# A change to a kernel

A Trainium2 kernel in Tile for eight cores. Each change is traced through the code before it is run; then its result is given, and at the end why.

## The inputs

From the reference program:

~~~python
D_MODEL = 1024
BATCH = 1
SEQ = 1024
DEPTH = 1
N_META = 16
CHUNK = 128
META_PAD = (-N_META) % CHUNK
RET_HEADS = 8
RET_DK = 64
RET_DV = 128
RET_QK_W = RET_HEADS * RET_DK
RET_V_W = RET_HEADS * RET_DV
MLA_HEADS = 8
MLA_Q_RANK = 384
MLA_KV_RANK = 256
MLA_NOPE = 64
MLA_ROPE = 32
MLA_DV = 64
MLA_QK = MLA_NOPE + MLA_ROPE
D_FF = ((-(-8 * D_MODEL // 3) + 255) // 256) * 256
ROPE_BASE = 10000.0
RMS_EPS = 1e-6
GN_EPS = 1e-5
SPLIT_SIZES = (RET_QK_W, RET_QK_W, RET_V_W, RET_V_W, MLA_Q_RANK, MLA_KV_RANK, MLA_ROPE, D_MODEL, D_MODEL)
SPLIT_IDX = tuple(int(s) for s in np.cumsum(SPLIT_SIZES)[:-1])
D_IN = int(sum(SPLIT_SIZES))
kernel_name = "hybrid_retention_mla_gated_encoder"
_drawn_inputs = setup_float32
def setup_float32(seed: int = 0) -> dict:
    key = jax.random.key(0)
    ks = jax.random.split(key, 24)
    f32 = jnp.float32
    def nrm(k, shape, fan_in):
        return jax.random.normal(k, shape, f32) * (fan_in ** -0.5)
    def gain(k, shape):
        return 1.0 + 0.02 * jax.random.normal(k, shape, f32)
    h_idx = jnp.arange(RET_HEADS, dtype=f32)
    gamma = 1.0 - 2.0 ** (-5.0 - h_idx)
    decay_base = jnp.log(-jnp.log(gamma))
    return {
        'x': jax.random.normal(ks[0], (BATCH, SEQ, D_MODEL), f32),
        'meta_tokens': jax.random.normal(ks[1], (N_META, D_MODEL), f32),
        'norm_mix_w': gain(ks[2], (DEPTH, D_MODEL)),
        'w_in': nrm(ks[3], (DEPTH, D_MODEL, D_IN), D_MODEL),
        'ret_decay_fwd': decay_base[None] + 0.05 * jax.random.normal(ks[4], (DEPTH, RET_HEADS), f32),
        'ret_decay_bwd': decay_base[None] + 0.05 * jax.random.normal(ks[5], (DEPTH, RET_HEADS), f32),
        'ret_gn_w': gain(ks[6], (DEPTH, RET_V_W)),
        'w_ret_out': nrm(ks[7], (DEPTH, RET_V_W, D_MODEL), RET_V_W),
        'mla_q_norm_w': gain(ks[8], (DEPTH, MLA_Q_RANK)),
        'w_uq': nrm(ks[9], (DEPTH, MLA_Q_RANK, MLA_HEADS * MLA_QK), MLA_Q_RANK),
        'mla_kv_norm_w': gain(ks[10], (DEPTH, MLA_KV_RANK)),
        'w_uk': nrm(ks[11], (DEPTH, MLA_KV_RANK, MLA_HEADS * MLA_NOPE), MLA_KV_RANK),
        'w_uv': nrm(ks[12], (DEPTH, MLA_KV_RANK, MLA_HEADS * MLA_DV), MLA_KV_RANK),
        'w_mla_out': nrm(ks[13], (DEPTH, MLA_HEADS * MLA_DV, D_MODEL), MLA_HEADS * MLA_DV),
        'w_o': nrm(ks[14], (DEPTH, D_MODEL, D_MODEL), D_MODEL),
        'norm_ffn_w': gain(ks[15], (DEPTH, D_MODEL)),
        'w_ffn_gate': nrm(ks[16], (DEPTH, D_MODEL, D_FF), D_MODEL),
        'w_ffn_up': nrm(ks[17], (DEPTH, D_MODEL, D_FF), D_MODEL),
        'w_ffn_down': nrm(ks[18], (DEPTH, D_FF, D_MODEL), D_FF),
        'norm_final_w': gain(ks[19], (D_MODEL,)),
    }
def setup_float32(seed=0):
    import zlib
    import numpy as np
    out = dict(_drawn_inputs(seed))
    spreads = {}
    factors = {'norm_mix_w': 3.718,
     'ret_gn_w': 7.971,
     'mla_q_norm_w': 8.0,
     'mla_kv_norm_w': 8.0,
     'norm_ffn_w': 12.805,
     'norm_final_w': 8.057}
    for name, (base, spread) in spreads.items():
        noise = np.random.default_rng([zlib.crc32(name.encode()), seed]).standard_normal(out[name].shape)
        drawn = base * np.exp(spread * noise) if base else spread * noise
        out[name] = __import__('jax').numpy.asarray(drawn.astype(out[name].dtype))
    for name, factor in factors.items():
        out[name] = (out[name] * factor).astype(out[name].dtype)
    return out
def setup_inputs():
    return {k: jnp.asarray(v).astype(jnp.bfloat16) for k, v in setup_float32(0).items()}
~~~

## The kernel

This version passes the check below.

~~~python
from contextlib import ExitStack
import numpy as np
import concourse.bass as bass
from concourse import mybir
F32, BF, FP16 = mybir.dt.float32, mybir.dt.bfloat16, mybir.dt.float16
AF, OP, AX = mybir.ActivationFunctionType, mybir.AluOpType, mybir.AxisListType
GROUP = [list(range(8))]
T, D, FF, NM = 1024, 1024, 2816, 16
SC = 96.0 ** -0.5
def input_shard_spec():
    m = ("core_a", "core_b", "hbm")
    return {
        "x": (None, m, None),
        "w_uq": (None, None, m),
        "w_uk": (None, None, m),
        "w_uv": (None, None, m),
        "ret_decay_fwd": (None, m),
        "ret_decay_bwd": (None, m),
        "ret_gn_w": (None, m),
    }
def rope_table(dim):
    half = dim // 2
    inv = (10000.0 ** (-np.arange(half, dtype=np.float32) / half)).astype(np.float32)
    ang = np.arange(T + NM, dtype=np.float32)[:, None] * inv[None, :]
    c, s = np.cos(ang), np.sin(ang)
    return np.stack([c, c], 1), np.stack([-s, s], 1)
def constants():
    rc, rs = rope_table(64)
    mc, ms = rope_table(32)
    ret = np.concatenate([rc[:, 0], rs.reshape(-1, 64)], 1)
    mla = np.concatenate([mc.reshape(-1, 32), ms.reshape(-1, 32)], 1)
    p = np.arange(128)
    cols = np.stack([127 - p, p, p + 1, 128 - p, np.maximum(15 - p, 0), 0 * p, 0 * p, 0 * p], 1)
    dec = np.concatenate([p[None] - p[:, None], cols], 1)
    cs = (np.concatenate([mla[16:, 0:32].T, mla[16:, 32:64].T], 0) * SC).astype(np.float16)
    rot = ret[16:].reshape(8, 128, 96).transpose(1, 0, 2).reshape(128, 768)
    rot = np.concatenate([rot, dec], 1).astype(np.float16)
    return ret[:16].astype(np.float16), mla.astype(np.float32), cs, rot
def kernel(tc, ins, outs):
    nc = tc.nc
    E = mybir.EngineType
    with (
        tc.sbuf_pool(name="sb", bufs=1) as sb,
        tc.psum_pool(name="ps", bufs=1) as ps,
        tc.manual_schedule(engines={E.PE, E.Activation, E.DVE, E.Pool, E.SP}),
    ):
        body(tc, nc, sb, ps, ins, outs[0])
def body(tc, nc, sb, ps, ins, out):
    ret_np, mla_np, cs_np, rot_np = constants()
    c_ret = nc.inline_tensor(ret_np, name="c_ret")
    c_mla = nc.inline_tensor(mla_np, name="c_mla")
    c_cs = nc.inline_tensor(cs_np, name="c_cs")
    c_rot = nc.inline_tensor(rot_np, name="c_rot")
    c_id16 = nc.inline_tensor(np.eye(128, dtype=np.float16), name="c_id16")
    w_in = ins["w_in"][0].rearrange("(k p) n -> p k n", p=128)
    SYNC = mybir.DependencyInfo(mybir.DependencyClass.Sync, mybir.DependencyReason.DATA)
    flat = lambda ap: ap.rearrange("p t f -> p (t f)")
    v4 = lambda ap: ap.rearrange("p (b t) -> p b t", t=128)
    big = lambda name: ps.tile([128, 2, 512], F32, name=name, tag="big", bufs=2)
    mm = lambda name: ps.tile([128, 512], F32, name=name, tag="mm", bufs=4)
    tr = lambda name: ps.tile([128, 1024], FP16, name=name, tag="mm", bufs=4)
    half = lambda hf: slice(4 * hf, 4 * hf + 4)
    cols = lambda c: slice(512 * c, 512 * c + 512)
    opened, streams = [], []
    def exchange(shared, sems=1):
        if opened:
            opened.pop().__exit__(None, None, None)
        cm = tc.collective(replica_groups=GROUP, shared_outs=shared, sems=sems, stream=len(streams))
        streams.append(cm)
        cc = cm.__enter__()
        opened.append(cm)
        return cc
    bulk = []
    def load(dst, src, bound=True):
        d = nc.sync.dma_start(out=dst, in_=src)
        if len(bulk) >= 3 and bound:
            tc.add_manual_dep(d.ins, bulk[-3].name, SYNC, reason="bounded prefetch")
        bulk.append(d.ins)
        return d
    def behind(d, trig):
        tc.add_manual_dep(d.ins, trig.ins.name, SYNC, reason="behind the exchange")
        return d
    def small(dst, src, eng):
        return eng.dma_start(out=dst, in_=src, allow_slow_non_contiguous=True)
    vec = lambda v, k: v[0].rearrange("(k p) -> p k", p=128)
    x_meta = sb.tile([16, D], BF, name="x_meta", tag="sA")
    nc.gpsimd.dma_start(out=x_meta[:], in_=ins["meta_tokens"][:, :])
    x_own = sb.tile([128, D], BF, name="x_own")
    nc.sync.dma_start(out=x_own[:], in_=ins["x"][0])
    id16 = sb.tile([128, 128], FP16, name="id16")
    nc.scalar.dma_start(out=id16[:], in_=c_id16[:, :])
    nwr = sb.tile([16, 128], BF, name="nwr")
    for i, key in enumerate(("norm_mix_w", "norm_ffn_w")):
        nc.scalar.dma_start(out=nwr[8 * i:8 * i + 8, :], in_=ins[key][0].rearrange("(k p) -> k p", p=128))
    wh = sb.tile([128, 8, 384], BF, name="wh", tag="wh")
    wc = sb.tile([128, 8, 672], BF, name="wc", tag="W")
    for cs in (slice(384, 672), slice(0, 384)):
        for i in range(2):
            nc.sync.dma_start(out=wc[:, 4 * i:4 * i + 4, cs], in_=w_in[:, 4 * i:4 * i + 4, 3072 + cs.start:3072 + cs.stop])
    ucall = sb.tile([128, 8, D], FP16, name="ucall", tag="U")
    call = sb.tile([128, 8, 768], FP16, name="call", tag="C")
    oall = sb.tile([128, 8, 64], FP16, name="oall")
    yall = sb.tile([128, 8, 128], FP16, name="yall")
    cc0 = exchange([ucall[:], call[:], oall[:], yall[:]], sems=5)
    pid = nc.partition_id()
    mrot_own = sb.tile([128, 64], F32, name="mrot_own")
    small(mrot_own[:], c_mla[bass.ds(pid * 128 + 16, 128), :], nc.gpsimd)
    qkw = sb.tile([128, 6], BF, name="qkw")
    small(qkw[:, 0:3], ins["mla_q_norm_w"][0].rearrange("(p k) -> p k", k=3), nc.sync)
    small(qkw[:, 3:5], ins["mla_kv_norm_w"][0].rearrange("(p k) -> p k", k=2), nc.sync)
    small(qkw[:, 5:6], ins["ret_gn_w"][0].rearrange("(p o) -> p o", o=1), nc.sync)
    wuq = sb.tile([128, 3, 96], BF, name="wuq")
    nc.sync.dma_start(out=wuq[:], in_=ins["w_uq"][0].rearrange("(p k) n -> p k n", k=3))
    wukv = sb.tile([128, 2, 2, 64], BF, name="wukv")
    small(wukv[:, 0], ins["w_uk"][0].rearrange("(p k) n -> p k n", k=2), nc.sync)
    small(wukv[:, 1], ins["w_uv"][0].rearrange("(p k) n -> p k n", k=2), nc.sync)
    def head_weights(parts):
        for off, base, n in parts:
            d = nc.sync.dma_start(out=wh[:, :, off:off + n], in_=w_in[:, :, bass.ds(pid * n + base, n)])
        return d
    head_weights(((0, 0, 64), (64, 512, 64)))
    mrotm = sb.tile([16, 64], F32, name="mrotm")
    nc.sync.dma_start(out=mrotm[:], in_=c_mla[0:16, :])
    qcs = sb.tile([128, T], FP16, name="qcs")
    nc.sync.dma_start(out=qcs[64:128, :], in_=c_cs[:, :])
    nhalf = sb.tile([128, 8], F32, name="nhalf")
    nc.vector.memset(nhalf[:], -0.5)
    ones = sb.tile([128, 128], FP16, name="ones")
    nc.vector.memset(ones[:], 1.0)
    cnat = sb.tile([128, 768], FP16, name="cnat")
    nc.vector.memset(cnat[:, 640:704], 0.0)
    nc.vector.memset(qcs[0:64, :], SC)
    av = sb.tile([128, 9, 65], FP16, name="av")
    nc.vector.memset(av[:, :, 64:65], 1.0)
    ak2 = sb.tile([97, T + NM], FP16, name="ak2")
    nc.vector.memset(ak2[96:97, :], 1.0)
    st = sb.tile([128, 8, 128], F32, name="st", tag="gd")
    nc.vector.memset(st[64:128, 0, :], 0.0)
    cmn = sb.tile([16, 384], FP16, name="cmn")
    nc.vector.memset(cmn[:, 256:320], 0.0)
    def rstd(dst, ms, eps, n=1, p=128):
        tmp = sb.tile([128, 8], F32, name="rtmp", bufs=4)
        nc.vector.tensor_scalar(tmp[:p, :n], ms, 1.0, eps, op0=OP.mult, op1=OP.add)
        return nc.gpsimd.tensor_tensor(dst, tmp[:p, :n], nhalf[:p, :n], op=OP.pow)
    junk = lambda: sb.tile([128, D], BF, name="junk", bufs=1)
    junkv = lambda: sb.tile([128, 512], BF, name="junkv", bufs=1)
    warm = lambda n: [nc.tensor.matmul(pw[:, 0:128], ones[:], ones[:], start=True, stop=True) for _ in range(n)]
    pw = mm("warm")
    warm(34)
    sso = sb.tile([128, 4], F32, name="sso")
    nc.scalar.activation(junk()[:, 0:512], x_own[:, 0:512], AF.Square, scale=1.0 / 32, accum_out=sso[:, 0:1])
    nc.vector.scalar_tensor_tensor(junkv()[:], x_own[:, 512:1024], 1.0 / D, x_own[:, 512:1024], op0=OP.mult, op1=OP.mult, accum_out=sso[:, 1:2])
    nwf = sb.tile([128, 2, 8], F32, name="nwf")
    r_own = sb.tile([128, 2], F32, name="r_own")
    rt = sb.tile([128, 1], F32, name="rt")
    nc.vector.scalar_tensor_tensor(rt[:], sso[:, 0:1], 1e-6, sso[:, 1:2], op0=OP.add, op1=OP.add)
    nc.gpsimd.tensor_tensor(r_own[:, 0:1], rt[:], nhalf[:, 0:1], op=OP.pow)
    nc.tensor.matmul(pw[:, 256:272], nwr[:], id16[0:16, 0:16], start=True, stop=True)
    nc.vector.tensor_copy(nwf[:].rearrange("p a k -> p (a k)"), pw[:, 256:272])
    dg = sb.tile([128, 128], FP16, name="dg", bufs=2)
    nc.vector.tensor_scalar(dg[:], id16[:], r_own[:, 0:1], None, op0=OP.mult)
    uT = sb.tile([128, 8, 128], FP16, name="uT")
    pto = [mm("pt_own0"), mm("pt_own1")]
    for k in range(8):
        nc.tensor.matmul(pto[k // 4][:, 128 * (k % 4):128 * (k % 4) + 128], x_own[:, 128 * k:128 * k + 128], dg[:], start=True, stop=True)
    nc.vector.tensor_tensor(uT[:, 4:8, :], v4(pto[1][:]), nwf[:, 0, 4:8].unsqueeze(2).to_broadcast((128, 4, 128)), op=OP.mult)
    for k in range(4):
        nc.scalar.activation(uT[:, k, :], pto[0][:, 128 * k:128 * k + 128], AF.Copy, scale=nwf[:, 0, k:k + 1])
    nc.scalar.activation(junk()[0:16, :], x_meta[:], AF.Square, scale=1.0 / 32, accum_out=sso[0:16, 3:4])
    def rope(dst, src, cos, sin, shape, eng, dt=F32):
        p, n, h = shape
        a, b = (sb.tile([128, 4 if h == 32 else 1, 2, h], dt, name=f"rope_{i}{h}", bufs=3)[:p, :n] for i in "ab")
        eng.tensor_tensor(a, src, cos, op=OP.mult)
        for i in range(2):
            eng.tensor_tensor(b[:, :, i, :], src[:, :, 1 - i, :], sin[:, :, i, :], op=OP.mult)
        eng.tensor_tensor(dst, a, b, op=OP.add)
    h16 = lambda ap: ap.rearrange("p (n a h) -> p n a h", n=1, a=2)
    pck, pcq = mm("pck"), mm("pcq")
    for k in range(8):
        nc.tensor.matmul(pck[:, 0:288], uT[:, k, :], wc[:, k, 384:672], start=k == 0, stop=k == 7)
    for k in range(8):
        nc.tensor.matmul(pcq[:, 0:384], uT[:, k, :], wc[:, k, 0:384], start=k == 0, stop=k == 7)
    ss = sb.tile([128, 4], F32, name="ss_c")
    rc = sb.tile([128, 4], F32, name="r_c")
    qkwf = sb.tile([128, 6], F32, name="qkwf")
    pack = sb.tile([128, 768], FP16, name="pack")
    nc.scalar.activation(junk()[:, 0:256], pck[:, 0:256], AF.Square, scale=1.0 / 16, accum_out=ss[:, 1:2])
    rstd(rc[:, 1:2], ss[:, 1:2], 1e-6)
    rstd(r_own[0:16, 1:2], sso[0:16, 3:4], 1e-6, p=16)
    rope(h16(cnat[:, 704:736]), h16(pck[:, 256:288]), h16(mrot_own[:, 0:32]), h16(mrot_own[:, 32:64]), (128, 1, 16), nc.vector)
    nc.vector.tensor_copy(cnat[:, 736:768], cnat[:, 704:736])
    pmaj = lambda ap, k: ap.rearrange("p (j k) -> p j k", k=k)
    kmaj = lambda ap, k: ap.rearrange("p (k j) -> p j k", k=k)
    nc.vector.tensor_scalar(kmaj(cnat[:, 384:640], 2), pmaj(pck[:, 0:256], 2), rc[:, 1:2], None, op0=OP.mult)
    nc.scalar.activation(junk()[:, 0:384], pcq[:, 0:384], AF.Square, scale=384.0 ** -0.5, accum_out=ss[:, 0:1])
    ptk, ptq = tr("pt_ck"), tr("pt_cq")
    for j in (3, 4, 5):
        nc.tensor.transpose(ptk[:, 128 * (j % 3):128 * (j % 3) + 128], cnat[:, 128 * j:128 * j + 128], id16[:])
    nc.vector.tensor_copy(pack[:, 384:768], ptk[:, 0:384])
    inc = cc0.remote_dma_broadcast_einops(call[:, :, 384:768], pack[:, 384:768], remote_sem=cc0.sems[0], repeat="R p f -> S p R f")
    rstd(rc[:, 0:1], ss[:, 0:1], 1e-6)
    dgm = sb.tile([16, 16], FP16, name="dgm")
    nc.vector.tensor_scalar(dgm[:], id16[0:16, 0:16], r_own[0:16, 1:2], None, op0=OP.mult)
    uTm = sb.tile([128, 8, 16], FP16, name="uTm")
    pt = mm("pt_meta")
    for k in range(8):
        nc.tensor.matmul(pt[:, 16 * k:16 * k + 16], x_meta[:, 128 * k:128 * k + 128], dgm[:], start=True, stop=True)
    nc.vector.tensor_tensor(uTm[:], pt[:, 0:128].rearrange("p (k t) -> p k t", k=8), nwf[:, 0, :].unsqueeze(2).to_broadcast((128, 8, 16)), op=OP.mult)
    nc.vector.tensor_copy(qkwf[:], qkw[:])
    wuqs = sb.tile([128, 3, 128], FP16, name="wuqs")
    wukvs = sb.tile([128, 2, 128], FP16, name="wukvs")
    for i in range(2):
        nc.vector.tensor_tensor(wukvs[:, :, 64 * i:64 * i + 64], wukv[:, i], qkwf[:, 3:5].unsqueeze(2).to_broadcast((128, 2, 64)), op=OP.mult)
    nc.vector.tensor_tensor(wuqs[:, :, 0:96], wuq[:], qkwf[:, 0:3].unsqueeze(2).to_broadcast((128, 3, 96)), op=OP.mult)
    nc.vector.tensor_copy(wuqs[:, :, 96:112], wuqs[:, :, 80:96])
    nc.vector.tensor_copy(wuqs[:, :, 112:128], wuqs[:, :, 64:80])
    nc.scalar.activation(kmaj(cnat[:, 0:384], 3), pmaj(pcq[:, 0:384], 3), AF.Copy, scale=rc[:, 0:1])
    for j in range(3):
        nc.tensor.transpose(ptq[:, 128 * j:128 * j + 128], cnat[:, 128 * j:128 * j + 128], id16[:])
    packed = nc.vector.tensor_copy(pack[:, 0:384], ptq[:, 0:384])
    behind(head_weights(((128, 1024, 128),)), packed)
    incq = cc0.remote_dma_broadcast_einops(call[:, :, 0:384], pack[:, 0:384], remote_sem=cc0.sems[4], repeat="R p f -> S p R f")
    pcm = mm("pcm")
    for k in range(8):
        nc.tensor.matmul(pcm[0:16, 0:288], uTm[:, k, :], wc[:, k, 384:672], start=k == 0, stop=k == 7)
    nc.scalar.activation(junk()[0:16, 0:256], pcm[0:16, 0:256], AF.Square, scale=1.0 / 16, accum_out=ss[0:16, 2:3])
    rstd(rc[0:16, 2:3], ss[0:16, 2:3], 1e-6, p=16)
    inc0 = cc0.remote_dma_broadcast_einops(ucall[:], flat(uT[:]), remote_sem=cc0.sems[1], repeat="R p f -> S p R f")
    cc0.wait_inc(cc0.sems[0], inc, acquire=[call[:, :, 384:768]], expected_ns=3000)
    cc0.wait_inc(cc0.sems[4], incq, acquire=[call[:, :, 0:384]], expected_ns=5500)
    cc0.wait_inc(cc0.sems[1], inc0, acquire=[ucall[:]], expected_ns=11000)
    id32 = sb.tile([128, 128], F32, name="id32")
    first_w = nc.gpsimd.tensor_copy(id32[:], id16[:])
    behind(head_weights(((256, 2048, 128),)), first_w)
    crotm = sb.tile([16, 96], FP16, name="crotm")
    behind(nc.sync.dma_start(out=crotm[:], in_=c_ret[:, :]), first_w)
    dcy = sb.tile([128, 2], BF, name="dcy")
    for i, key in enumerate(("ret_decay_fwd", "ret_decay_bwd")):
        small(dcy[:, i:i + 1], ins[key][0:1, 0:1].to_broadcast((128, 1)), nc.sync)
    crd = sb.tile([128, 904], FP16, name="crd")
    nc.sync.dma_start(out=crd[:], in_=c_rot[:, :])
    crot = crd[:, 0:768].rearrange("p (t f) -> p t f", t=8)
    cdec = crd[:, 768:904]
    def ring(name, k, n, src, at=None, bound=True):
        at = sb.tile([128, 4096], BF, name=name, tag="ring", bufs=9) if at is None else at
        r = at[:, :k * n].rearrange("p (k n) -> p k n", k=k)
        for h in range(2):
            load(r[:, h * k // 2:(h + 1) * k // 2], src[:, h * k // 2:(h + 1) * k // 2], bound)
        return r
    wg = [ring(f"wg{i}", 8, 512, w_in[:, :, 3744 + 512 * i:4256 + 512 * i]) for i in range(4)]
    wro, wmo, wo = ([ring(f"{key}{i}", 4, D, ins[key][0].rearrange("(k p) n -> p k n", p=128)[:, 4 * i:4 * i + 4, :]) for i in range(n)]
                    for key, n in (("w_ret_out", 2), ("w_mla_out", 1), ("w_o", 2)))
    wf_bc = sb.tile([128, D], BF, name="wf_bc")
    load(wf_bc[:], ins["norm_final_w"].rearrange("(o d) -> o d", o=1).to_broadcast((128, D)))
    FCH = [(512 * i, min(512, FF - 512 * i)) for i in range(6)]
    w_gate = ins["w_ffn_gate"][0].rearrange("(k p) n -> p k n", p=128)
    w_up = ins["w_ffn_up"][0].rearrange("(k p) n -> p k n", p=128)
    w_down = ins["w_ffn_down"][0].rearrange("(k p) n -> p k n", p=128)
    prj = sb.tile([128, 9, 256], FP16, name="prj", tag="P")
    def meta_ret():
        pmm = mm("pmm")
        for k in range(8):
            nc.tensor.matmul(pmm[0:16, 0:256], uTm[:, k, :], wh[:, k, 0:256], start=k == 0, stop=k == 7)
        nc.scalar.copy(prj[0:16, 8, 0:256], pmm[0:16, 0:256])
    xTo = sb.tile([128, 2, 512], BF, name="xTo")
    def x_transposed():
        for a in range(2):
            ptx = mm("ptx")
            for b in range(4):
                k = 4 * a + b
                nc.tensor.matmul(ptx[:, 128 * b:128 * b + 128], x_own[:, 128 * k:128 * k + 128], id16[:], start=True, stop=True)
            nc.scalar.copy(xTo[:, a, :], ptx[:])
    sel = sb.tile([128, 96], FP16, name="sel")
    nc.gpsimd.tensor_copy(sel[:], id16[:, 0:96])
    nc.gpsimd.tensor_copy(sel[96:128, 64:96], id16[96:128, 96:128])
    idn = sb.tile([128, 128], FP16, name="idn")
    nc.gpsimd.tensor_scalar(idn[:], id16[:], -1.0, None, op0=OP.mult)
    gnh = sb.tile([128, 1], F32, name="gnh")
    nc.gpsimd.tensor_scalar(gnh[:], qkwf[:, 5:6], 0.5, None, op0=OP.mult)
    cmeta = sb.tile([128, 3, 16], FP16, name="cmeta")
    rgt = sb.tile([128, 8, 128], FP16, name="rgt", tag="rgt")
    sg = sb.tile([128, 8, 128], FP16, name="sg", tag="sg")
    qkr = sb.tile([128, 9, 128], FP16, name="qkr")
    qfb = sb.tile([128, 8, 128], FP16, name="qfb", tag="qfb")
    kfb = sb.tile([128, 9, 128], FP16, name="kfb", tag="kfb")
    ed = sb.tile([128, 4], F32, name="ed")
    dm = sb.tile([128, 128], F32, name="dm")
    mask = sb.tile([128, 128], F32, name="mask")
    wv = sb.tile([128, 8], F32, name="wv")
    wks = sb.tile([128, 8], F32, name="wks")
    r4 = lambda ap: ap.rearrange("p t (b h) -> p t b h", b=2)
    def rot(p, t0, n, c, tab, eng):
        ts, cs = slice(t0, t0 + n), slice(c, c + 64)
        rope(r4(qkr[:p, ts, cs]), r4(prj[:p, ts, cs]), tab[:, :, 0:32].unsqueeze(2).to_broadcast((p, n, 2, 32)), r4(tab[:, :, 32:96]), (p, n, 32), eng, FP16)
    def ret_proj(t):
        pm = mm("pm")
        for k in range(8):
            nc.tensor.matmul(pm[:, 0:256], ucall[:, t, 128 * k:128 * k + 128], wh[:, k, 0:256], start=k == 0, stop=k == 7)
        nc.scalar.copy(prj[:, t, :], pm[:, 0:256])
    phg = [None, None]
    def ret_g(hf):
        phg[hf] = mm("phg")
        for i in range(4):
            for k in range(8):
                nc.tensor.matmul(phg[hf][:, 128 * i:128 * i + 128], ucall[:, 4 * hf + i, 128 * k:128 * k + 128], wh[:, k, 256:384], start=k == 0, stop=k == 7)
        nc.scalar.activation(rgt[:, half(hf), :], v4(phg[hf][:]), AF.Tanh, scale=0.5)
    def decays_a():
        nc.scalar.activation(ed[:, 0:2], dcy[:], AF.Exp)
        nc.gpsimd.tensor_copy(ed[0:64, 2:3], ed[0:64, 0:1])
        nc.gpsimd.tensor_copy(ed[64:128, 2:3], ed[64:128, 1:2])
        for c, e in ((0, 0), (1, 1), (2, 0), (3, 1), (4, 0)):
            nc.gpsimd.tensor_scalar(wv[:, c:c + 1], cdec[:, 128 + c:129 + c], ed[:, e:e + 1], None, op0=OP.mult)
        nc.gpsimd.tensor_scalar(wv[:, 5:6], ed[:, 2:3], 128.0, None, op0=OP.mult)
        nc.vector.tensor_scalar(dm[:], cdec[:, 0:128], ed[:, 0:1], None, op0=OP.mult)
        nc.gpsimd.tensor_scalar(ed[:, 3:4], ed[:, 1:2], -1.0, None, op0=OP.mult)
        nc.vector.scalar_tensor_tensor(dm[:], cdec[:, 0:128], ed[:, 3:4], dm[:], op0=OP.mult, op1=OP.max)
    def decays_b():
        nc.scalar.activation(wv[:, 0:6], wv[:, 0:6], AF.Exp, scale=-1.0)
        nc.scalar.activation(mask[:], dm[:], AF.Exp, scale=-1.0)
        nc.gpsimd.tensor_scalar(wks[:, 0:5], wv[:, 0:5], 0.125, None, op0=OP.mult)
        rot(16, 8, 1, 64, crotm[:].unsqueeze(1), nc.gpsimd)
        nc.gpsimd.tensor_scalar(kfb[0:16, 8, 0:64], qkr[0:16, 8, 64:128], wks[0:16, 4:5], None, op0=OP.mult)
    def ret_rot(hf):
        hs = half(hf)
        rot(128, 4 * hf, 4, 64, crot[:, hs], nc.vector)
        for i in range(2):
            nc.vector.tensor_scalar(kfb[:, hs, 64 * i:64 * i + 64], qkr[:, hs, 64:128], wks[:, i:i + 1], None, op0=OP.mult)
        rot(128, 4 * hf, 4, 0, crot[:, hs], nc.gpsimd)
    def ret_q(hf):
        hs = half(hf)
        for i in range(2):
            nc.vector.tensor_scalar(qfb[:, hs, 64 * i:64 * i + 64], qkr[:, hs, 0:64], wv[:, 2 + i:3 + i], None, op0=OP.mult)
    def ret_sg(hf):
        hs = half(hf)
        nc.vector.scalar_tensor_tensor(sg[:, hs, :], rgt[:, hs, :], 1.0, v4(phg[hf][:]), op0=OP.add, op1=OP.mult)
    keys = call[:, :, 640:768]
    aq = sb.tile([128, T], FP16, name="aq")
    aq2 = sb.tile([97, T], FP16, name="aq2")
    mx = sb.tile([128, 8], F32, name="mx")
    mxm = sb.tile([128, 8], F32, name="mxm")
    nm = sb.tile([128, 8], FP16, name="nm")
    on = sb.tile([128, 8, 64], FP16, name="on")
    pTT = []
    rs_o = sb.tile([128, 8], F32, name="rs_o")
    def meta_c():
        nc.vector.tensor_scalar(kmaj(cmn[:, 0:256], 2), pmaj(pcm[0:16, 0:256], 2), rc[0:16, 2:3], None, op0=OP.mult)
        rope(h16(cmn[:, 320:352]), h16(pcm[0:16, 256:288]), h16(mrotm[:, 0:32]), h16(mrotm[:, 32:64]), (16, 1, 16), nc.vector)
        nc.vector.tensor_copy(cmn[:, 352:384], cmn[:, 320:352])
    def meta_t():
        pt = tr("pt_cm")
        for j in range(3):
            nc.tensor.transpose(pt[:, 16 * j:16 * j + 16], cmn[:, 128 * j:128 * j + 128], id16[0:16, 0:16])
        nc.vector.tensor_copy(flat(cmeta[:]), pt[:, 0:48])
    def mla_q(hf):
        pq = mm("pq")
        for k in range(3):
            nc.tensor.matmul(pq[:], wuqs[:, k, :], call[:, half(hf), 128 * k:128 * k + 128], start=k == 0, stop=k == 2)
        nc.vector.tensor_tensor(aq[:, cols(hf)], pq[:], qcs[:, cols(hf)], op=OP.mult)
    def mla_k(hf):
        pk = mm("pk")
        for k in range(2):
            nc.tensor.matmul(pk[0:64, :], wukvs[:, k, 0:64], call[:, half(hf), 384 + 128 * k:512 + 128 * k], start=k == 0, stop=k == 1)
        nc.scalar.copy(keys[0:64, half(hf), :], v4(pk[0:64, :]))
    def mla_km():
        pk = mm("pk")
        for k in range(2):
            nc.tensor.matmul(pk[0:64, 0:16], wukvs[:, k, 0:64], cmeta[:, k, :], start=k == 0, stop=k == 1)
        nc.scalar.copy(cmeta[0:64, 2, :], pk[0:64, 0:16])
        pv = mm("pvm")
        for k in range(2):
            nc.tensor.matmul(pv[0:16, 0:64], cmeta[:, k, :], wukvs[:, k, 64:128], start=k == 0, stop=k == 1)
        nc.scalar.copy(av[0:16, 8, 0:64], pv[0:16, 0:64])
    def mla_mm():
        psm = mm("psm")
        for t in range(8):
            nc.tensor.matmul(psm[:, 16 * t:16 * t + 16], aq[:, 128 * t:128 * t + 128], cmeta[:, 2, :], start=True, stop=True)
        nc.vector.reduce_max(out=mxm[:], in_=psm[:, 0:128].rearrange("p (t m) -> p t m", t=8), axis=AX.X)
    def mla_ak2():
        nc.gpsimd.tensor_copy(ak2[0:96, 0:T].rearrange("p (t f) -> p t f", t=8), keys[0:96])
        nc.gpsimd.tensor_copy(ak2[0:96, T:T + NM], cmeta[0:96, 2, :])
    def mla_max(t):
        pS = big("pS")
        for j in range(2):
            nc.tensor.matmul(pS[:, j, :], aq[:, 128 * t:128 * t + 128], keys[:, 4 * j:4 * j + 4, :], start=True, stop=True)
        nc.vector.reduce_max(out=mx[:, t:t + 1], in_=pS[:], axis=AX.XY)
        if t % 4 == 3:
            nc.vector.tensor_tensor(nm[:, half(t // 4)], mx[:, half(t // 4)], mxm[:, half(t // 4)], op=OP.max)
    def mla_sel(hf):
        p2 = mm("p2")
        nc.tensor.matmul(p2[0:96, :], sel[:], aq[:, cols(hf)], start=True, stop=True)
        nc.scalar.copy(aq2[0:96, cols(hf)], p2[0:96, :])
    def mla_row(hf):
        pr = mm("pr")
        for i in range(4):
            t = 4 * hf + i
            nc.tensor.matmul(pr[96:97, 128 * i:128 * i + 128], nm[:, t:t + 1], idn[:], start=True, stop=True)
        nc.vector.tensor_copy(aq2[96:97, cols(hf)], pr[96:97, :])
    def mla_exp(hf, j):
        if j == 0:
            pTT.append(sb.tile([128, 9, 512], FP16, name=f"pT{hf}", tag="W"))
        pS = big("pST")
        for a in range(2):
            kt = 2 * j + a
            nc.tensor.matmul(pS[:, a, :], ak2[0:97, 128 * kt:128 * kt + 128], aq2[:, cols(hf)], start=True, stop=True)
        nc.scalar.activation(pTT[hf][:, 2 * j:2 * j + 2, :], pS[:], AF.Exp)
    def mla_expm(hf):
        pS = mm("pSm")
        nc.tensor.matmul(pS[0:16, :], ak2[0:97, T:T + NM], aq2[:, cols(hf)], start=True, stop=True)
        nc.scalar.activation(pTT[hf][0:16, 8, :], pS[0:16, :], AF.Exp)
    def mla_v():
        pv = mm("pv")
        pvv = pv[:].rearrange("p (t f) -> p t f", t=8)
        for t in range(8):
            for k in range(2):
                nc.tensor.matmul(pvv[:, t, :], call[:, t, 384 + 128 * k:512 + 128 * k], wukvs[:, k, 64:128], start=k == 0, stop=k == 1)
        nc.scalar.copy(av[:, 0:8, 0:64], pvv)
    def mla_pv(hf):
        hs = half(hf)
        po = mm("po")
        pov = po[:, 0:260].rearrange("p (t f) -> p t f", t=4)
        for i in range(4):
            for kt in (8, 0, 1, 2, 3, 4, 5, 6, 7):
                kp = 128 if kt < 8 else 16
                nc.tensor.matmul(pov[:, i, :], pTT[hf][:kp, kt, 128 * i:128 * i + 128], av[:kp, kt, :], start=kt == 8, stop=kt == 7)
        nc.vector.reciprocal(rs_o[:, hs], pov[:, :, 64])
        nc.vector.tensor_tensor(on[:, hs, :], pov[:, :, 0:64], rs_o[:, hs].unsqueeze(2).to_broadcast((128, 4, 64)), op=OP.mult)
    def mla_send():
        inc = cc0.remote_dma_broadcast_einops(oall[:], on[:], remote_sem=cc0.sems[2], rearrange="R p S f -> S p R f")
        cc0.wait_inc(cc0.sems[2], inc, acquire=[oall[:]], expected_ns=2500)
    stb = sb.tile([128, 8, 128], BF, name="stb", tag="sA")
    qT = sb.tile([64, 8, 128], FP16, name="rqT", tag="rqT")
    kT = sb.tile([64, 8, 128], FP16, name="rkT", tag="rkT")
    qfbT = sb.tile([128, 8, 128], FP16, name="qfbT", tag="rqfbT")
    vb = prj[:, :, 128:256]
    smk = sb.tile([128, 8, 128], BF, name="smk")
    yT = sb.tile([128, 8, 128], FP16, name="yT", tag="rkT")
    ygn = sb.tile([128, 8, 128], FP16, name="ygn", tag="rgt")
    yg = sb.tile([128, 8, 128], FP16, name="yg", tag="qfb")
    mv = sb.tile([128, 8, 2], F32, name="mv")
    rs_y = sb.tile([128, 8], F32, name="rs_y")
    nb = sb.tile([128, 8], F32, name="nb")
    pys = [None, None]
    def ret_tr(i):
        src, dst, w = ((qkr[:, 0:8, 0:64], qT, 64), (qkr[:, 0:8, 64:128], kT, 64), (qfb, qfbT, 128))[i]
        pt = tr("pt_r") if i == 2 else ps.tile([128, 2048], FP16, name="pt_r", tag="big", bufs=2)[:, 0:1024]
        for t in range(8):
            nc.tensor.transpose(pt[0:w, 128 * t:128 * t + 128], src[:, t, :], id16[:])
        if i == 0:
            nc.scalar.activation(flat(dst[:]), pt[0:w, :], AF.Copy, scale=0.125)
        else:
            nc.scalar.copy(flat(dst[:]), pt[0:w, :])
    def ret_state():
        for a in range(2):
            pst = mm("pst")
            pv_ = v4(pst[:])
            for s in range(4 * a, 4 * a + 4):
                if s == 0:
                    nc.tensor.matmul(pv_[0:64, 0, :], kfb[0:16, 8, 0:64], prj[0:16, 8, 128:256], start=True, stop=True)
                    continue
                nc.tensor.matmul(pv_[0:64, s % 4, :], kfb[:, s - 1, 0:64], prj[:, s - 1, 128:256], start=True, stop=True)
                nc.tensor.matmul(pv_[64:128, s % 4, :], kfb[:, 8 - s, 64:128], prj[:, 8 - s, 128:256], start=True, stop=True)
            for s in range(4 * a, 4 * a + 4):
                if s == 0:
                    nc.vector.tensor_copy(st[0:64, 0, :], pv_[0:64, 0, :])
                else:
                    nc.vector.scalar_tensor_tensor(st[:, s, :], st[:, s - 1, :], wv[:, 5:6], pv_[:, s % 4, :], op0=OP.mult, op1=OP.add)
    def ret_stb():
        nc.gpsimd.tensor_copy(stb[0:64], st[0:64])
        nc.scalar.copy(stb[64:128], st[64:128, ::-1, :])
    def ret_score(hf):
        psS = mm("psS")
        for i in range(4):
            t = 4 * hf + i
            nc.tensor.matmul(psS[:, 128 * i:128 * i + 128], kT[:, t, :], qT[:, t, :], start=True, stop=True)
        nc.vector.tensor_tensor(smk[:, half(hf), :], v4(psS[:]), mask[:].unsqueeze(1).to_broadcast((128, 4, 128)), op=OP.mult)
    def ret_y(hf):
        py = pys[hf] = mm("py")
        for i in range(4):
            t = 4 * hf + i
            o = py[:, 128 * i:128 * i + 128]
            nc.tensor.matmul(o, smk[:, t, :], vb[:, t, :], start=True, stop=False)
            nc.tensor.matmul(o, qfbT[:, t, :], stb[:, t, :], start=False, stop=True)
        st6 = sb.tile([128, 4, 6], F32, name="st6", bufs=2)
        for i in range(4):
            t = 4 * hf + i
            nc.vector.bn_stats(st6[:, i, :], py[:, 128 * i:128 * i + 128])
        for i in range(4):
            nc.vector.bn_aggr(mv[:, 4 * hf + i, :], st6[:, i, :])
        rstd(rs_y[:, half(hf)], mv[:, half(hf), 1], 1e-5, n=4)
    def ret_norm(hf):
        hs = half(hf)
        if hf:
            for i in range(4):
                t = 4 * hf + i
                nc.vector.tensor_scalar(ygn[:, t, :], pys[hf][:, 128 * i:128 * i + 128], mv[:, t, 0:1], rs_y[:, t:t + 1], op0=OP.subtract, op1=OP.mult)
            return
        nc.vector.scalar_tensor_tensor(nb[:, hs], mv[:, hs, 0], -1.0, rs_y[:, hs], op0=OP.mult, op1=OP.mult)
        for i in range(4):
            t = 4 * hf + i
            nc.scalar.activation(ygn[:, t, :], pys[hf][:, 128 * i:128 * i + 128], AF.Identity, scale=rs_y[:, t:t + 1], bias=nb[:, t:t + 1])
    def ret_gate(hf):
        hs = half(hf)
        nc.vector.tensor_tensor(yg[:, hs, :], ygn[:, hs, :], sg[:, hs, :], op=OP.mult)
    def ret_send():
        pt = tr("pt_y")
        for t in range(8):
            nc.tensor.transpose(pt[:, 128 * t:128 * t + 128], yg[:, t, :], id16[:])
        nc.vector.tensor_scalar(flat(yT[:]), pt[:], gnh[:], None, op0=OP.mult)
        inc = cc0.remote_dma_broadcast_einops(yall[:], yT[:], remote_sem=cc0.sems[3], rearrange="R p S f -> S p R f")
        cc0.wait_inc(cc0.sems[3], inc, acquire=[yall[:]], expected_ns=2500)
    gt = sb.tile([128, 4, 512], FP16, name="gt")
    pgs = [None] * 4
    def gates(c, part=None):
        if part in (None, 0):
            pgs[c] = mm("pg")
        for b in range(4) if part is None else (2 * part, 2 * part + 1):
            for k in range(8):
                nc.tensor.matmul(pgs[c][:, 128 * b:128 * b + 128], wg[c][:, k, 128 * b:128 * b + 128], uT[:, k, :], start=k == 0, stop=k == 7)
        if part in (None, 1):
            nc.scalar.activation(gt[:, c, :], pgs[c][:], AF.Tanh, scale=0.5)
    def proj(dst, w, src, nk, b0, n):
        for k in range(nk):
            for b in range(n):
                cs = slice(128 * (b0 + b), 128 * (b0 + b) + 128)
                nc.tensor.matmul(dst[:, 128 * b:128 * b + 128], w[k // 4][:, k % 4, cs], src[:, k, :], start=k + b == 0, stop=k + b == nk + n - 2)
    mla_k(0)
    mla_k(1)
    meta_c()
    mla_q(0)
    mla_q(1)
    mla_max(0)
    x_transposed()
    mla_max(1)
    meta_t()
    mla_km()
    mla_max(2)
    mla_mm()
    mla_v()
    mla_max(3)
    mla_sel(0)
    mla_sel(1)
    mla_ak2()
    ret_proj(0)
    mla_row(0)
    mla_max(4)
    ret_proj(1)
    meta_ret()
    mla_exp(0, 0)
    mla_max(5)
    ret_proj(2)
    mla_exp(0, 1)
    mla_max(6)
    ret_proj(3)
    mla_exp(0, 2)
    mla_max(7)
    decays_a()
    ret_proj(4)
    mla_exp(0, 3)
    mla_expm(0)
    decays_b()
    ret_rot(0)
    mla_row(1)
    ret_proj(5)
    ret_proj(6)
    ret_q(0)
    ret_proj(7)
    spare = sb.tile([128, 2, 4096], BF, name="spareU", tag="U")
    spare = [spare[:, 0, :], spare[:, 1, :], sb.tile([128, 4096], BF, name="spareC", tag="C")[:]]
    wgu, wdn = [], []
    for c, (o, n) in enumerate(FCH):
        wgu.append([ring(f"w{a}{c}", 8, n, w[:, :, o:o + n], spare.pop(0) if spare else None) for a, w in (("gate", w_gate), ("up", w_up))])
    for o, n, kk in ((0, 384, 8), (384, 384, 8), (768, 256, 16)):
        for k0 in range(0, 22, kk):
            k1 = min(22, k0 + kk)
            wdn.append((o, n, k0, k1, ring(f"wdown{o}_{k0}", k1 - k0, n, w_down[:, k0:k1, o:o + n], bound=False)))
    ret_rot(1)
    mla_pv(0)
    ret_state()
    ret_tr(1)
    ret_tr(0)
    ret_stb()
    ret_q(1)
    mla_exp(1, 0)
    ret_g(0)
    ret_tr(2)
    ret_score(0)
    ret_score(1)
    ret_sg(0)
    ret_g(1)
    ret_y(0)
    ret_y(1)
    ret_sg(1)
    mla_exp(1, 1)
    gates(0)
    ret_norm(0)
    mla_exp(1, 2)
    ret_norm(1)
    gates(1)
    mla_exp(1, 3)
    mla_expm(1)
    ret_gate(0)
    ret_gate(1)
    ret_send()
    gates(2)
    mla_pv(1)
    mla_send()
    gates(3)
    oT = sb.tile([128, 4, 128], FP16, name="oT")
    mb = sb.tile([128, 8, 128], F32, name="mb", tag="gd")
    mT = sb.tile([128, 8, 128], BF, name="mT", tag="rqT")
    gtv = lambda i, b0, n: v4(flat(gt[:, 2 * i:2 * i + 2, :]))[:, b0:b0 + n, :]
    for b0, n in ((0, 4), (4, 4)):
        pyr = mm("pyr")
        proj(pyr, wro, yall, 8, b0, n)
        if b0 == 0:
            pt = tr("pt_o")
            for k in range(4):
                nc.tensor.transpose(pt[:, 128 * k:128 * k + 128], flat(oall[:, 2 * k:2 * k + 2, :]), id16[:])
            nc.scalar.copy(flat(oT[:]), pt[:, 0:512])
        nc.vector.scalar_tensor_tensor(mb[:, b0:b0 + n, :], gtv(0, b0, n), 1.0, v4(pyr[:, 0:128 * n]), op0=OP.add, op1=OP.mult)
    for b0, n in ((0, 2), (2, 3), (5, 3)):
        pym = mm("pym")
        proj(pym, wmo, oT, 4, b0, n)
        ma = sb.tile([128, 4, 128], F32, name="ma", tag="g1", bufs=2)[:, 0:n, :]
        nc.vector.scalar_tensor_tensor(ma, gtv(1, b0, n), 1.0, v4(pym[:, 0:128 * n]), op0=OP.add, op1=OP.mult)
        nc.vector.tensor_tensor(mT[:, b0:b0 + n, :], ma, mb[:, b0:b0 + n, :], op=OP.add)
    h2T = sb.tile([128, 8, 128], F32, name="h2T", tag="P")
    u2T = sb.tile([128, 8, 128], BF, name="u2T", tag="sA")
    sqT = sb.tile([128, 8, 128], BF, name="sqT", tag="sg")
    xTv = v4(flat(xTo[:]))
    for b0, n in ((0, 4), (4, 3), (7, 1)):
        ph = mm("ph")
        proj(ph, wo, mT, 8, b0, n)
        bs = slice(b0, b0 + n)
        nc.vector.scalar_tensor_tensor(h2T[:, bs, :], v4(ph[:, 0:128 * n]), 0.5, xTv[:, bs, :], op0=OP.mult, op1=OP.add)
        nc.vector.tensor_tensor(u2T[:, bs, :], h2T[:, bs, :], nwf[:, 1, bs].unsqueeze(2).to_broadcast((128, n, 128)), op=OP.mult)
        nc.scalar.activation(sqT[:, bs, :], h2T[:, bs, :], AF.Square)
    sq = sb.tile([128, 6], F32, name="sq")
    r2 = sb.tile([128, 2], F32, name="r2")
    r2b = sb.tile([128, 128], FP16, name="r2b")
    aT = sb.tile([128, 22, 128], BF, name="aT", tag="W")
    def ffn_half(c, a):
        n = FCH[c][1]
        pg = mm("pgu")
        for k in range(8):
            for b in range(n // 128):
                nc.tensor.matmul(pg[:, 128 * b:128 * b + 128], wgu[c][a][:, k, 128 * b:128 * b + 128], u2T[:, k, :], start=k + b == 0, stop=k + b == 6 + n // 128)
        return pg
    def factor_a():
        pss = big("pss")[:, 0, :]
        for b in range(8):
            nc.tensor.matmul(pss[:, 0:1], sqT[:, b, :], ones[:, 0:1], start=b == 0, stop=b == 7)
        nc.vector.tensor_scalar(sq[:, 5:6], pss[:, 0:1], 1.0 / D, None, op0=OP.mult)
        rstd(r2[:, 0:1], sq[:, 5:6], 1e-6)
        dg2 = sb.tile([128, 128], FP16, name="dg", bufs=2)
        nc.vector.tensor_scalar(dg2[:], id16[:], r2[:, 0:1], None, op0=OP.mult)
        return dg2
    def factor_b(dg2):
        prb = big("prb")[:, 0, :]
        nc.tensor.matmul(prb[:, 0:128], ones[:], dg2[:], start=True, stop=True)
        nc.vector.tensor_copy(r2b[:], prb[:, 0:128])
    h2 = sb.tile([128, D], F32, name="h2", tag="wh")
    def h2_natural():
        ptn = big("ptn")
        for b in range(8):
            nc.tensor.transpose(ptn[:, b // 4, 128 * (b % 4):128 * (b % 4) + 128], h2T[:, b, :], id32[:])
        nc.scalar.copy(h2[:].rearrange("p (a f) -> p a f", a=2), ptn[:])
    for c, (o, n) in enumerate(FCH):
        nb_ = n // 128
        pg = ffn_half(c, 0)
        if c == 0:
            dg2 = factor_a()
            h2_natural()
        pu = ffn_half(c, 1)
        if c == 0:
            factor_b(dg2)
            yfin = sb.tile([128, 8, D], BF, name="yfin", tag="U")
            rall = sb.tile([128, 8, 1], F32, name="rall")
            cc4 = exchange([yfin[:], rall[:]], sems=5)
        rb = r2b[:].unsqueeze(1).to_broadcast((128, nb_, 128))
        g1 = sb.tile([128, 512], F32, name="g1", bufs=2)
        nc.vector.tensor_tensor(v4(g1[:, 0:n]), v4(pg[:, 0:n]), rb, op=OP.mult)
        sl = sb.tile([128, 512], BF, name="sl", bufs=2)
        nc.scalar.activation(sl[:, 0:n], g1[:, 0:n], AF.Silu)
        sr = sb.tile([128, 512], BF, name="sr", bufs=2)
        nc.vector.tensor_tensor(v4(sr[:, 0:n]), v4(sl[:, 0:n]), rb, op=OP.mult)
        nc.vector.tensor_tensor(flat(aT[:, 4 * c:4 * c + nb_, :]), pu[:, 0:n], sr[:, 0:n], op=OP.mult)
    yo = sb.tile([128, D], BF, name="yo", tag="rqfbT")
    h3 = sb.tile([128, D], F32, name="h3", tag="gd")
    pd = [big("pd"), big("pd")]
    PIECES = ((0, 384, pd[0][:, 0, 0:384]), (384, 384, pd[1][:, 0, 0:384]), (768, 128, pd[0][:, 1, 0:128]), (896, 128, pd[1][:, 1, 0:128]))
    for q, (o, n, pq) in enumerate(PIECES):
        cs = slice(o, o + n)
        for wo_, wn, k0, k1, w in wdn:
            if wo_ <= o < wo_ + wn:
                for k in range(k0, k1):
                    nc.tensor.matmul(pq, aT[:, k, :], w[:, k - k0, o - wo_:o - wo_ + n], start=k == 0, stop=k == 21)
        nc.vector.tensor_tensor(h3[:, cs], pq, h2[:, cs], op=OP.add)
        nc.vector.tensor_tensor(yo[:, cs], h3[:, cs], wf_bc[:, cs], op=OP.mult)
        nc.scalar.activation(junk()[:, 0:n], h3[:, cs], AF.Square, scale=1.0 / 32, accum_out=sq[:, q:q + 1])
        if q == 2:
            nc.vector.reduce_sum(out=sq[:, 4:5], in_=sq[:, 0:3], axis=AX.X)
        inc = cc4.remote_dma_broadcast_einops(yfin[:, :, cs], yo[:, cs], remote_sem=cc4.sems[q], repeat="R p f -> S p R f")
    nc.vector.scalar_tensor_tensor(sq[:, 5:6], sq[:, 3:4], 1e-6, sq[:, 4:5], op0=OP.add, op1=OP.add)
    nc.gpsimd.tensor_tensor(r2[:, 1:2], sq[:, 5:6], nhalf[:, 0:1], op=OP.pow)
    inc2 = cc4.remote_dma_broadcast_einops(rall[:], r2[:, 1:2], remote_sem=cc4.sems[4], repeat="R p f -> S p R f")
    for q, (o, n, pq) in enumerate(PIECES):
        cc4.wait_inc(cc4.sems[q], inc, acquire=[yfin[:, :, o:o + n]], expected_ns=3000)
    cc4.wait_inc(cc4.sems[4], inc2, acquire=[rall[:]], expected_ns=2000)
    opened.pop().__exit__(None, None, None)
    out_t = out[0].rearrange("(r p) d -> p r d", p=128)
    nc.vector.tensor_scalar(yfin[:, 0, 0:512], yfin[:, 0, 0:512], rall[:, 0, 0:1], None, op0=OP.mult)
    nc.vector.tensor_scalar(yfin[:, 0, 512:1024], yfin[:, 0, 512:1024], rall[:, 0, 0:1], None, op0=OP.mult)
    for r in (1, 2, 4, 5, 3, 6, 7):
        if r in (3, 6):
            nc.scalar.activation(yfin[:, r, :], yfin[:, r, :], AF.Copy, scale=rall[:, r, 0:1])
        else:
            nc.vector.tensor_scalar(yfin[:, r, :], yfin[:, r, :], rall[:, r, 0:1], None, op0=OP.mult)
    nc.sync.dma_start(out=out_t[:, 0, 0:512], in_=yfin[:, 0, 0:512])
    nc.sync.dma_start(out=out_t[:, 0, 512:1024], in_=yfin[:, 0, 512:1024])
    for lo, hi in ((1, 3), (3, 6), (6, 8)):
        nc.sync.dma_start(out=out_t[:, lo:hi, :], in_=yfin[:, lo:hi, :])
~~~

## The check

Each version is built for the chip and then run in the instruction-level simulator with its race detector on. The run must end, and the outputs must be finite and agree with the reference within bounds. A version can fail by a data race, a semaphore race, a deadlock, NaN or inf, wrong values, a read of memory that it has not written, or a refusal by the build. The simulator fills memory that was never written with NaN and refuses most reads of bytes that still belong to an earlier tile. Tile gives a tile its slot at its first write; tiles of one tag take their slots in the order in which the code first writes them, while other ready work may be reordered; a deadlock over slots is found when the kernel is built. The race detector takes semaphore waits and drains, with what follows from them, as order. Queue order serves between TensorE's matmuls and transposes, except in the row-tile case below; on another engine it does not order a compute instruction's write after an earlier compute instruction's read, whatever the distance. It also counts as data races, when nothing orders them, two engines on one PSUM bank and 32-partition quadrant, reads included; two matmuls from different row tiles of one tiling mode into one bank and quadrant; and two Pool instructions in which different Q7 cores both read or both write the same 16 partitions, the cores being counted from each operand's start partition. A wait on an engine's compute instruction covers its earlier compute instructions. Most reads of SBUF or PSUM bytes last written under another tensor's name are refused, padding included.

## Change 1, to the kernel above

~~~diff
--- before.py
+++ after.py
@@ -85,13 +85,13 @@
     vec = lambda v, k: v[0].rearrange("(k p) -> p k", p=128)
     x_meta = sb.tile([16, D], BF, name="x_meta", tag="sA")
     nc.gpsimd.dma_start(out=x_meta[:], in_=ins["meta_tokens"][:, :])
+    nwr = sb.tile([16, 128], BF, name="nwr")
+    for i, key in enumerate(("norm_mix_w", "norm_ffn_w")):
+        nc.gpsimd.dma_start(out=nwr[8 * i:8 * i + 8, :], in_=ins[key][0].rearrange("(k p) -> k p", p=128))
     x_own = sb.tile([128, D], BF, name="x_own")
     nc.sync.dma_start(out=x_own[:], in_=ins["x"][0])
     id16 = sb.tile([128, 128], FP16, name="id16")
     nc.scalar.dma_start(out=id16[:], in_=c_id16[:, :])
-    nwr = sb.tile([16, 128], BF, name="nwr")
-    for i, key in enumerate(("norm_mix_w", "norm_ffn_w")):
-        nc.scalar.dma_start(out=nwr[8 * i:8 * i + 8, :], in_=ins[key][0].rearrange("(k p) -> k p", p=128))
     wh = sb.tile([128, 8, 384], BF, name="wh", tag="wh")
     wc = sb.tile([128, 8, 672], BF, name="wc", tag="W")
     for cs in (slice(384, 672), slice(0, 384)):
@@ -298,12 +298,14 @@
             nc.tensor.matmul(pm[:, 0:256], ucall[:, t, 128 * k:128 * k + 128], wh[:, k, 0:256], start=k == 0, stop=k == 7)
         nc.scalar.copy(prj[:, t, :], pm[:, 0:256])
     phg = [None, None]
-    def ret_g(hf):
-        phg[hf] = mm("phg")
-        for i in range(4):
+    def ret_g(hf, part=None):
+        if not part:
+            phg[hf] = mm("phg")
+        for i in range(4) if part is None else (2 * part, 2 * part + 1):
             for k in range(8):
                 nc.tensor.matmul(phg[hf][:, 128 * i:128 * i + 128], ucall[:, 4 * hf + i, 128 * k:128 * k + 128], wh[:, k, 256:384], start=k == 0, stop=k == 7)
-        nc.scalar.activation(rgt[:, half(hf), :], v4(phg[hf][:]), AF.Tanh, scale=0.5)
+        if part != 0:
+            nc.scalar.activation(rgt[:, half(hf), :], v4(phg[hf][:]), AF.Tanh, scale=0.5)
     def decays_a():
         nc.scalar.activation(ed[:, 0:2], dcy[:], AF.Exp)
         nc.gpsimd.tensor_copy(ed[0:64, 2:3], ed[0:64, 0:1])
@@ -448,7 +450,7 @@
         if i == 0:
             nc.scalar.activation(flat(dst[:]), pt[0:w, :], AF.Copy, scale=0.125)
         else:
-            nc.scalar.copy(flat(dst[:]), pt[0:w, :])
+            (nc.scalar.copy if i == 2 else nc.vector.tensor_copy)(flat(dst[:]), pt[0:w, :])
     def ret_state():
         for a in range(2):
             pst = mm("pst")
@@ -530,35 +532,35 @@
     mla_q(1)
     mla_max(0)
     x_transposed()
+    meta_t()
     mla_max(1)
-    meta_t()
+    meta_ret()
+    mla_max(2)
     mla_km()
-    mla_max(2)
     mla_mm()
     mla_v()
     mla_max(3)
     mla_sel(0)
     mla_sel(1)
+    ret_proj(0)
     mla_ak2()
-    ret_proj(0)
     mla_row(0)
     mla_max(4)
     ret_proj(1)
-    meta_ret()
     mla_exp(0, 0)
     mla_max(5)
+    decays_a()
     ret_proj(2)
     mla_exp(0, 1)
     mla_max(6)
+    decays_b()
     ret_proj(3)
     mla_exp(0, 2)
     mla_max(7)
-    decays_a()
+    ret_rot(0)
     ret_proj(4)
     mla_exp(0, 3)
     mla_expm(0)
-    decays_b()
-    ret_rot(0)
     mla_row(1)
     ret_proj(5)
     ret_proj(6)
@@ -578,32 +580,33 @@
     ret_state()
     ret_tr(1)
     ret_tr(0)
+    mla_exp(1, 0)
     ret_stb()
     ret_q(1)
-    mla_exp(1, 0)
-    ret_g(0)
+    ret_g(0, 0)
     ret_tr(2)
     ret_score(0)
     ret_score(1)
+    ret_g(0, 1)
+    ret_y(0)
+    ret_y(1)
     ret_sg(0)
     ret_g(1)
-    ret_y(0)
-    ret_y(1)
-    ret_sg(1)
     mla_exp(1, 1)
-    gates(0)
     ret_norm(0)
     mla_exp(1, 2)
     ret_norm(1)
-    gates(1)
-    mla_exp(1, 3)
-    mla_expm(1)
+    ret_sg(1)
+    gates(0)
     ret_gate(0)
     ret_gate(1)
     ret_send()
-    gates(2)
+    mla_exp(1, 3)
+    mla_expm(1)
+    gates(1)
     mla_pv(1)
     mla_send()
+    gates(2)
     gates(3)
     oT = sb.tile([128, 4, 128], FP16, name="oT")
     mb = sb.tile([128, 8, 128], F32, name="mb", tag="gd")
~~~

### Trace

1. The hunks in order.
- Loads: the `nwr` tile and its two DMAs move from the `nc.scalar` queue to `nc.gpsimd`, ahead of `x_own`. Touches `nwr` [16,128] BF.
- `ret_g(hf, part=None)`: may be split into i = 0,1 and i = 2,3. Touches `phg` (tag "mm", 4 bufs) and `rgt`.
- `ret_tr`: for i == 1 the evacuation goes from ACT to DVE. Touches a "big" PSUM tile and `kT`.
- First schedule hunk: `meta_t`, `meta_ret`, `mla_km`, `ret_proj(0)`, `decays_a`, `decays_b` and `ret_rot(0)` move. Touches `prj`, `cmeta`, `wv`, `wks`, `kfb`, "mm" slots.
- Second schedule hunk: `mla_exp(1, 0)` moves before `ret_stb`; `ret_g(0)` is split around the scores; `ret_y` moves before `ret_sg(0)`; `ret_sg(1)` moves after both `ret_norm` calls; `gates` and `ret_send` move. Touches "mm", "big", and SBUF tags "rgt", "qfb", "W", "rkT", "sg".

2. `nwr` loads. Are both halves written before the read `nc.tensor.matmul(pw[:, 256:272], nwr[:], id16[0:16, 0:16], ...)`? i = 0 writes rows 0-7, i = 1 rows 8-15, so all 16 rows are written under that name. No cast and no transpose is involved, and the Trainium skill (DMA: Bandwidth & Descriptors) allows plain DMAs from GpSimd. The DMAs remain traced accesses of `nwr`, so the matmul waits for them.

3. `ret_g` branches. `part=0`: `not part` is true, `phg` is allocated, i runs over (0, 1), and `part != 0` is false, so no Tanh. `part=1`: no allocation, i runs over (2, 3), then Tanh over the whole of `phg[0]`. `part=None` keeps the old form. All four 128-column blocks are written before the Tanh, each with its own start, and each group is finished before the next opens. Closed.

4. `ret_tr(1)` on DVE: `(nc.scalar.copy if i == 2 else nc.vector.tensor_copy)(flat(dst[:]), pt[0:w, :])`, w = 64, with an FP16 PSUM source and an SBUF destination. The PSUM page permits VectorE reads of any dtype. The "big" tag has 2 slots: `ret_tr(1)`, `ret_tr(0)`, then the `pST` of `mla_exp(1, 0)`, which waits for one of them. The DVE copy stands behind `ret_state`'s additions, whose matmuls are earlier on PE. No cycle here.

5. Meta moves. `meta_t` reads `cmn`, finished by `meta_c` before it, and the 256:320 zeros come from the early memset. `mla_km` still follows `meta_t`. `meta_ret` reads `uTm` and `wh[:, k, 0:256]`, loaded by the first `head_weights` and the one behind `packed`; both are traced earlier. It becomes the first writer of `prj`; tag "P" has only the later `h2T` as its other tile. `mla_mm` still follows `mla_km`.

6. Decays. `decays_b` needs wv columns 0-5; `decays_a` writes 0-4 and 5 and is now two calls earlier. It also reads `prj[0:16, 8]`, written by `meta_ret`. `ret_rot(0)` reads `prj` tiles 0-3, and `ret_proj(0)` through `ret_proj(3)` precede it; `wks` is written too. The Pool order is still `mla_ak2`, `decays_a`, `decays_b`, `ret_rot(0)`, so no new pair of Pool neighbours appears. Closed.

7. "mm" slots in the second schedule hunk. First writes: `phg0`, `pt_r`, `psS`, `psS`, then `py0`, `py1`, `phg1`. `phg0` is now held until `ret_sg(0)`, after `ret_y(1)`. Does `py0` get a slot? `pt_r` is released by the ACT copy into `qfbT`, and the two `psS` tiles by the DVE mask products; none of these waits for `py0`. With slots drawn from a free pool, `py0`, `py1` and `phg1` take those three while `phg0` keeps its own. Only a strict rotation would hand `phg0`'s slot to `py0`. The four live tiles fit, so the count alone gives no cycle.

8. Tag "W", one buffer: `pT0`, then `pT1`. `mla_pv(0)` reads `pT0` last and stands before `mla_exp(1, 0)`. `aT` follows `mla_pv(1)`. Closed.

9. Tag "rgt". The pool is `tc.sbuf_pool(name="sb", bufs=1)`, and two tiles share the tag: `rgt = sb.tile([128, 8, 128], FP16, name="rgt", tag="rgt")` and `ygn = sb.tile([128, 8, 128], FP16, name="ygn", tag="rgt")`. So there is one slot, and `ygn` can receive it only when every accessor of `rgt` has finished. Who reads `rgt` last? `ret_sg(hf)`: `nc.vector.scalar_tensor_tensor(sg[:, hs, :], rgt[:, hs, :], 1.0, ...)`. Before the change, `ret_sg(1)` stood ahead of `ret_norm(0)`, the first writer of `ygn`. Now the order is `ret_norm(0)`, `mla_exp(1, 2)`, `ret_norm(1)`, `ret_sg(1)`.

10. Following that by engine. `ret_norm(0)` issues four ACT writes `nc.scalar.activation(ygn[:, t, :], ...)` for t = 0..3. The first of them needs the slot, which `rgt` holds until `ret_sg(1)` on DVE. On DVE the order is: `nb` product of `ret_norm(0)`, then four `nc.vector.tensor_scalar(ygn[:, t, :], ...)` for t = 4..7 from `ret_norm(1)`, then `ret_sg(1)`. The DVE `ygn` writes also need the slot. They cannot start before `ret_sg(1)` has run, and `ret_sg(1)` is behind them on the same engine.

11. Can anything break the cycle? The two tiles have halves that look disjoint (`ret_norm(0)` writes 0-3 while `ret_sg(1)` reads `rgt` 4-7), but a slot belongs to a whole tile, and its release depends on all accessors. Could DVE run `ret_sg(1)` early? `tc.manual_schedule(engines={E.PE, E.Activation, E.DVE, E.Pool, E.SP})` lists DVE, so its instructions go in code order. The other input of `ret_sg(1)`, `phg[1]`, is no help. Could this become a read of another tile's bytes instead? That would need `ygn` to take the slot before the release, and the release includes the read in `ret_sg(1)`. So the slot wait closes into a cycle.

12. Remaining tags. `yg` shares "qfb" with `qfb`, last read in `ret_tr(2)`, before `ret_gate(0)`. `yT` shares "rkT" with `kT`, last read in `ret_score(1)`, before `ret_send`. `stb` on "sA" follows `x_meta`, long finished. `sg` is complete before `ret_gate(1)`. `ret_send` still comes before `mla_send`, and their semaphores 3 and 2 are unchanged.

13. Weighing. The loads, the split and the DVE evacuation hold, and the "mm" order holds with a free pool. The single "rgt" slot does not: `ygn`'s first write waits for a release that stands behind `ygn` writes on DVE. The cycle comes from fixed order, so it does not depend on timing. The forecast is a slot deadlock found at build time.

Verdict before the run: it deadlocks (chance of passing: 4 in 100).

### Result

The version deadlocked.

~~~text
concourse.bass_interp.DeadlockException: Deadlock detected!
Tile ygn_398 (needed by I-997, InstTensorScalarPtr from kernel.py::497) is waiting for a slot of tag 'rgt' of pool 'sb' (bufs=1); all of that tag's slots are held by rgt_375.
Tile wgate2_696 (needed by I-697, InstDMACopy from kernel.py::75) is waiting for a slot of tag 'ring' of pool 'sb' (bufs=9); all of that tag's slots are held by w_mla_out0_354, w_o0_357, w_o1_360, w_ret_out0_348, w_ret_out1_351, wg1_339, wg2_342, wg3_345, wup1_693.
If the tiles on a line above must be live at the same time, raise bufs= for their tag or give some of them another tag.
Core 0, ins I-698, InstDMACopy from kernel.py::75 deadlocked waiting for instruction I-697, InstDMACopy from kernel.py::75 to start in instruction I-698
Core 0, ins I-700, InstDMACopy from kernel.py::75 deadlocked waiting for instruction I-698, InstDMACopy from kernel.py::75 to start in instruction I-700
Core 0, ins I-704, InstDMACopy from kernel.py::75 deadlocked waiting for instruction I-703, InstDMACopy from kernels/tile_own_54d4c00350f
~~~

## Trying a fix

Steps 9 to 11 found it: `ygn_398` lacks the `rgt` slot (bufs=1) held by `rgt_375`. I-997 is the DVE write in `ret_norm(1)`, ahead of `ret_sg(1)`. The last `rgt` read must precede both norms. The `ring` line likely follows, `gates(1)` being blocked. The message is cut.

~~~diff
--- before.py
+++ after.py
@@ -594,8 +594,8 @@
     ret_g(1)
     mla_exp(1, 1)
+    ret_sg(1)
     ret_norm(0)
     mla_exp(1, 2)
     ret_norm(1)
-    ret_sg(1)
     gates(0)
     ret_gate(0)
~~~

With `ret_sg(1)` ahead of `ret_norm(0)`, every `rgt` access precedes the first `ygn` write, so the slot is released. It needs only `phg[1]` and its Tanh, both earlier. Four "mm" tiles, `phg0`, `py0`, `py1` and `phg1`, fit four slots, and `ret_sg(0)` frees one for `gates(0)`. `gates(1)` can then release the ring. The remaining risk is a race hidden by the deadlock in the moved decay or meta calls; none is found in the code. Chance of passing: 90 in 100.

The patched version passed the check.

The pass confirms the slot cycle and that no second fault in change 1 stops the check. It tests the hunks together and none alone, and the patched version was not run on a chip. The patch cures the fault. The cycle that was traced does not require the read of `rgt` to precede both norms: it asks only that `ret_sg(1)` stand ahead of the DVE writes of `ret_norm(1)`, since the writes of `ret_norm(0)` are on ACT and may wait there for the slot; that placement was not run. The patch gives up one part of the change, `ret_sg(1)` after both `ret_norm` calls. A separate slot for `ygn` would keep that order, at 2048 bytes a partition.

## Why change 1 failed

The deciding rule comes from Tile: a slot is freed only after all accessors of its tile, whichever halves they touch, and the code order that `tc.manual_schedule` fixes on DVE cannot be changed to free it sooner. In the passing kernel `ret_sg(1)` stood ahead of `ret_norm(0)`, so the last read of `rgt` came before the first write of `ygn`.

On a chip. The build stops while the instructions are being ordered, so no program exists and nothing reaches a chip.

The trace in hindsight. Steps 9 and 10 decided it, and they hold. The message does not show whether the ACT writes of `ret_norm(0)`, which step 10 names first, were also waiting.

Step 6 is false where it says `decays_a` "is now two calls earlier": between it and `decays_b` stand `ret_proj(2)`, `mla_exp(0, 1)` and `mla_max(6)`, so it is four calls ahead, and it moved up six calls from its old place after `mla_max(7)`. Its conclusion about `wv` is unaffected.

The patched version differs from the failing one only in the place of `ret_sg(1)`. Its pass settles the doubts on "big", "W", the `nwr` loads and the decays for the check. Step 7 took a free pool for "mm" without showing why; Tile does draw slots from a free pool, and the pass agrees with it.

To carry over. When a change moves a reader of a tile past the first write of another tile with the same tag, count the tag's slots. If the second tile must reuse the first tile's slot and the engine order is fixed, no access of the first tile may stand behind a write of the second, on the same engine or through a chain of waits. Putting every access of the first tile before the first write of the second is a simple way to be sure of this.
